# A change to a kernel

A Trainium2 kernel in Tile. Each change is traced through the code before it is run; then its result is given, and at the end why.

## The inputs

From the reference program:

~~~python
D_MODEL = 1024
BATCH = 1
SEQ = 1024
DEPTH = 1
PLE_DIM = 256
HG_HEADS = 4
HG_DK = 128
HG_DV = 128
HG_KW = HG_HEADS * HG_DK
HG_VW = HG_HEADS * HG_DV
HG_CHUNK = 64
FOX_HEADS = 8
FOX_DH = 64
FOX_W = FOX_HEADS * FOX_DH
FOX_BLOCK = 128
D_FF = ((-(-8 * D_MODEL // 3) + 255) // 256) * 256
EPS = 1e-6
OFF_HG_Q = 0
OFF_HG_F = OFF_HG_Q + HG_KW
OFF_HG_I = OFF_HG_F + HG_KW
OFF_HG_G = OFF_HG_I + HG_VW
OFF_FOX_Q = OFF_HG_G + HG_VW
OFF_FOX_K = OFF_FOX_Q + FOX_W
OFF_FOX_V = OFF_FOX_K + FOX_W
OFF_FOX_F = OFF_FOX_V + FOX_W
OFF_GATE = OFF_FOX_F + FOX_HEADS
IN_COLS = OFF_GATE + 2 * D_MODEL
kernel_name = "hgrn2_fox_gated_hybrid"
_drawn_inputs = setup_inputs
def setup_inputs(seed: int = 0) -> dict:
    key = jax.random.key(seed)
    ks = jax.random.split(key, 24)
    f32 = jnp.float32
    def w(k, shape, fan_in):
        return jax.random.normal(k, shape, f32) * (fan_in ** -0.5)
    def gain(k, shape):
        return 1.0 + 0.02 * jax.random.normal(k, shape, f32)
    return {
        "x": jax.random.normal(ks[0], (BATCH, SEQ, D_MODEL), f32),
        "p": jax.random.normal(ks[1], (DEPTH, BATCH, SEQ, PLE_DIM), f32),
        "norm_mix_g": gain(ks[2], (DEPTH, D_MODEL)),
        "w_in": w(ks[3], (DEPTH, D_MODEL, IN_COLS), D_MODEL),
        "hg_lb_logits": 0.1 * jax.random.normal(ks[4], (DEPTH + 1, HG_KW), f32),
        "hg_onorm_g": gain(ks[5], (DEPTH, HG_DV)),
        "fox_f_bias": jax.random.uniform(ks[6], (DEPTH, FOX_HEADS), f32, minval=1.0, maxval=4.0),
        "fox_q_norm_g": gain(ks[7], (DEPTH, FOX_DH)),
        "fox_k_norm_g": gain(ks[8], (DEPTH, FOX_DH)),
        "w_branch_a": w(ks[9], (DEPTH, HG_VW, D_MODEL), HG_VW),
        "w_branch_b": w(ks[10], (DEPTH, FOX_W, D_MODEL), FOX_W),
        "w_out": w(ks[11], (DEPTH, D_MODEL, D_MODEL), D_MODEL),
        "norm_ffn_g": gain(ks[12], (DEPTH, D_MODEL)),
        "w_ffn_gate": w(ks[13], (DEPTH, D_MODEL, D_FF), D_MODEL),
        "w_ffn_up": w(ks[14], (DEPTH, D_MODEL, D_FF), D_MODEL),
        "w_ffn_down": w(ks[15], (DEPTH, D_FF, D_MODEL), D_FF),
        "norm_ple_g": gain(ks[16], (DEPTH, D_MODEL)),
        "w_ple_gate": w(ks[17], (DEPTH, D_MODEL, D_MODEL), D_MODEL),
        "w_ple_proj": w(ks[18], (DEPTH, PLE_DIM, D_MODEL), PLE_DIM),
    }
def setup_inputs(seed=0):
    import zlib
    import numpy as np
    out = dict(_drawn_inputs(seed))
    spreads = {}
    factors = {'norm_mix_g': 5.052,
     'hg_lb_logits': 8.0,
     'hg_onorm_g': 7.57,
     'fox_q_norm_g': 8.0,
     'fox_k_norm_g': 8.0,
     'norm_ffn_g': 14.751,
     'norm_ple_g': 200.0,
     'w_ple_gate': 22.848,
     'p': 8.0,
     'w_ple_proj': 8.0}
    for name, (base, spread) in spreads.items():
        noise = np.random.default_rng([zlib.crc32(name.encode()), seed]).standard_normal(out[name].shape)
        drawn = base * np.exp(spread * noise) if base else spread * noise
        out[name] = __import__('jax').numpy.asarray(drawn.astype(out[name].dtype))
    for name, factor in factors.items():
        out[name] = (out[name] * factor).astype(out[name].dtype)
    return out
~~~

## The kernel

This version passes the check below. Parts that the changes do not touch are left out, as marked.

~~~python
import math
from contextlib import ExitStack
import numpy as np
import concourse.bass as bass
import concourse.tile as tile
from concourse import mybir
F32 = mybir.dt.float32
R = mybir.dt.float32r
U8 = mybir.dt.uint8
BF = mybir.dt.bfloat16
AF = mybir.ActivationFunctionType
ALU = mybir.AluOpType
AX = mybir.AxisListType
PSUM = bass.MemoryType.PSUM
DRAM = bass.MemoryType.DRAM
P = 128
T = 1024
D = 1024
KT = D // P
HALF = 512
D_FF = 2816
NFF = D_FF // P
HG_HEADS = 4
PAIRS = 4
# ... lines 25 to 29 left out
U_IN = 0
N_IN = 44
U_BR = U_IN + N_IN
U_OUT = U_BR + 8
U_GATE = U_OUT + 8
U_UP = U_GATE + NFF
U_DOWN = U_UP + NFF
U_PG = U_DOWN + NFF
U_PP = U_PG + 8
N_UNITS = U_PP + 2
# ... lines 40 to 49 stand in the diff
    act = nc.scalar.activation
    tt = nc.vector.tensor_tensor
    stt = nc.vector.scalar_tensor_tensor
    ptt = nc.gpsimd.tensor_tensor
    pts = nc.gpsimd.tensor_scalar
    mm = nc.tensor.matmul
    const = ctx.enter_context(tc.tile_pool(name="const", bufs=1))
    xpool = ctx.enter_context(tc.tile_pool(name="xpool", bufs=32))
    wpool = ctx.enter_context(tc.tile_pool(name="wpool", bufs=3))
    psum = ctx.enter_context(tc.tile_pool(name="psum", bufs=2, space=PSUM))
    dram = ctx.enter_context(tc.tile_pool(name="dram", bufs=1, space=DRAM))
    def bank(tag, bufs):
        return psum.tile([P, HALF], F32, tag=tag, bufs=bufs, name=f"ps_{tag}")
    zbank = lambda: bank("z", 3)
# ... lines 64 to 70 stand in the diff
    neghalf = cf[:, C_NH:C_NH + 32]
    sm = cf[:, C_SM:C_SM + N_SM]
    splits = {}
    def prep(u, pool=None, tag="w", bufs=None):
        if u in splits:
            return
        pl = pool or wpool
        raw = wpool.tile([P, D], F32, tag="raw", bufs=2, name="wraw")
        dma(raw, wts[u])
        hi = pl.tile([P, D], R, tag=tag + "hi", name="whi", bufs=bufs)
        lo = pl.tile([P, D], R, tag=tag + "lo", name="wlo", bufs=bufs)
# ... lines 82 to 95 stand in the diff
    order += [U_PG + j for j in range(8)]
    pos = {u: i for i, u in enumerate(order)}
    def weight(u, ahead=2):
        for i in range(pos[u], min(pos[u] + ahead + 1, len(order))):
            if (order[i] < U_GATE) == (u < U_GATE):
                prep(order[i])
        return splits.pop(u)
    def mm3(ps, w, x, k, first, last):
        mm(ps, w[0], x[0], start=first, stop=False)
        mm(ps, w[0], x[1], start=False, stop=False)
        mm(ps, w[1], x[0], start=False, stop=last)
    def project(u, xs, banks):
        hi, lo = weight(u)
# ... lines 109 to 113 left out
    def split_scaled(src, gain, h):
        hi = xpool.tile([P, HALF], R, tag="x", name="xhi")
        lo = xpool.tile([P, HALF], R, tag="x", name="xlo")
        act(hi, src, AF.Copy if gain is None else AF.Identity,
            scale=1.0 if gain is None else gain)
        if gain is None:
            tt(lo, src, hi.bitcast(F32), ALU.subtract)
        else:
            stt(lo, src, gain, hi.bitcast(F32), ALU.mult, ALU.subtract)
        return hi, lo
# ... lines 124 to 128 left out
    def rms_stats(acc, bank):
        ps = bank()
        for b in range(8):
            mm(ps[:, b:b + 1], acc[:, b * P:(b + 1) * P], ones1, start=True, stop=True)
        nat = const.tile([P, 8], F32, tag="nat", name="nat")
        r8 = const.tile([P, 8], F32, tag="r8", name="r8")
        nc.vector.tensor_scalar(nat, ps[:, 0:8], 1.0 / D, EPS, ALU.mult, ALU.add)
        ptt(r8, nat, neghalf[:, 0:8], ALU.pow)
        return r8
    def rms_spread(r8, bank):
        rb = const.tile([P, T], F32, tag="rb", name="rb")
        for h in range(2):
            pr = bank()
            broadcast_rows(r8, h, pr)
            nc.scalar.copy(rb[:, h * HALF:(h + 1) * HALF], pr)
        return rb
    hv = lambda t, h: t[:, h * HALF:(h + 1) * HALF]
# ... lines 146 to 152 stand in the diff
    page = lambda tag, bufs=None: hg.tile([P, T], F32, tag=tag, bufs=bufs, name=tag)
# ... lines 154 to 189 stand in the diff
    lm = const.tile([P, 4], F32, name="lm")
    tt(lm, sm[:, S_LB:S_LB + 4], sm[:, S_LB + 4:S_LB + 8], ALU.max)
    tt(le.rearrange("p (a b) -> p a b", a=2),
       sm[:, S_LB:S_LB + 8].rearrange("p (a b) -> p a b", a=2),
       lm.unsqueeze(1).broadcast_to([P, 2, 4]), ALU.subtract)
    act(le, le, AF.Exp)
    tt(lm, le[:, 0:4], le[:, 4:8], ALU.add)
    nc.vector.reciprocal(lm, lm)
    tt(lb, le[:, 0:4], lm, ALU.mult)
    nc.vector.tensor_scalar(oml, lb, -1.0, 1.0, ALU.mult, ALU.add)
    gq8 = const.tile([P, 1], F32, name="gq8")
    nc.vector.tensor_scalar(gq8, sm[:, S_GQ:S_GQ + 1], 0.125, None, ALU.mult)
    def zproj(u, dst=None):
        hi, lo = weight(u)
        if dst is None:
            z = zpool.tile([P, T], F32, tag="z", name="z")
            dst = [hv(z, 0), hv(z, 1)]
        else:
            z = None
        for h in range(2):
            ps = zbank()
            for k in range(KT):
                s = slice(k * P, (k + 1) * P)
                mm3(ps, (hi[:, s], lo[:, s]), hT[h][k], k, k == 0, k == KT - 1)
                run_deferred()
                if k == KT - 1:
                    tt(dst[h], ps, hv(rb, h), ALU.mult)
                yield
        return z
    deferred = []
    stream = []
    debt = [0.0]
    def defer(n, fn):
        deferred.append([n, fn])
# ... lines 224 to 228 left out
    def fill(n):
        debt[0] += n
        while debt[0] >= 1 and stream:
            debt[0] -= 1
            if next(stream[0], stream) is stream:
                stream.pop(0)
    def drain():
        debt[0] = 0.0
        while stream:
            fill(1)
        while deferred:
            deferred.pop(0)[1]()
# ... lines 241 to 281 stand in the diff
        nc.vector.tensor_scalar(Fp, Fp, oml[:, h:h + 1], lb[:, h:h + 1], ALU.mult, ALU.add)
        M = zpool.tile([P, T], F32, tag="z", name="M")
        nc.vector.tensor_scalar(M, Fp, TINY, BIG, ALU.is_lt, ALU.mult)
        stt(b, M, 1.0, Fp, ALU.max, ALU.mult)
        act(b, b, AF.Ln)
        stt(b, M, -64.0 * math.log(2.0) / BIG, b, ALU.mult, ALU.add)
        for c in range(8):
            cs = slice(c * P, (c + 1) * P)
# ... lines 290 to 366 stand in the diff
            ps = mbank()
# ... lines 368 to 374 stand in the diff
        Qh = E
        ptt(Qh, Qp, E, ALU.mult)
        st = [None]
        for g in range(2):
            fill(3 * rate)
            ps = mbank()
# ... lines 381 to 387 stand in the diff
                if c == 0:
                    nc.vector.tensor_copy(s, ps[:, 0:P])
                else:
                    stt(s, st[c], el[:, c:c + 1], ps[:, q * P:(q + 1) * P], ALU.mult, ALU.add)
# ... lines 392 to 397 stand in the diff
            fill(4 * rate)
            o = abank()
            ob.append(o)
# ... lines 401 to 409 stand in the diff
        fill(3 * rate)
        pst = mbank()
        for c in range(8):
            mm(pst[:, c:c + 1], sqs_[c // 4][:, (c % 4) * P:(c % 4 + 1) * P], ones1, start=True,
               stop=True)
        nc.vector.tensor_scalar(nat, pst[:, 0:8], 1.0 / P, EPS, ALU.mult, ALU.add)
        ptt(r8, nat, neghalf[:, 0:8], ALU.pow)
        fill(6 * rate)
        for g in range(2):
            pr = mbank()
            broadcast_rows(r8, g, pr)
            y = w2()
# ... lines 422 to 427 stand in the diff
        raws[pr].append(z)
    crow = dram.tile([16, T], F32, name="crow")
    def fox_gates():
        wfr = w2()[:, 0:64]
        dma(wfr, wf_in)
        wfs = w2().bitcast(R)[:, 0:320].rearrange("p (k c) -> p k c", c=40)
        nc.gpsimd.memset(wfs.bitcast(F32), 0.0)
        wfv = wfr.rearrange("p (k c) -> p k c", c=8)
        nc.scalar.copy(wfs[:, :, 0:8], wfv)
        tt(wfs[:, :, 32:40], wfv, wfs[:, :, 0:8].bitcast(F32), ALU.subtract)
# ... lines 438 to 451 left out
        act(c2, c2, AF.Exp, scale=-1.0)
        act(c2, c2, AF.Ln, bias=1.0)
        nc.vector.tensor_scalar(c1, c1, 0.0, -1.0, ALU.min, ALU.mult)
        tt(c1, c1, c2, ALU.add)
        one8 = cf[0:8, C_ONE:C_ONE + 1].broadcast_to([8, T])
        nc.vector.tensor_tensor_scan(c2, one8, c1, 0.0, ALU.mult, ALU.add)
        chi = page("G")[0:8].bitcast(R)
        clo = c1.bitcast(R)
        nc.scalar.copy(chi, c2)
        tt(clo, c2, chi.bitcast(F32), ALU.subtract)
        dma(crow[0:8], chi.bitcast(F32))
        dma(crow[8:16], clo.bitcast(F32))
# ... lines 464 to 498 stand in the diff
    fx = fstack.enter_context(tc.tile_pool(name="fx", bufs=2, side="right", reuse_waits="tile"))
    f2 = lambda dt=F32: fx.tile([P, HALF], dt, tag="w2", bufs=4, name="w2")
    fb = lambda t: t.bitcast(F32)
    QA = [fx.tile([P, T], R, tag=f"QA{i}", bufs=1, name="QA") for i in range(2)]
# ... lines 503 to 515 stand in the diff
        sqs = [f2(), f2()]
        for h in range(2):
            act(sqs[h], hv(z, h), AF.Square)
        fill(n)
        pst = mbank()
        for c in range(8):
            mm(pst[:, 2 * c:2 * c + 2], sqs[c // 4][:, (c % 4) * P:(c % 4 + 1) * P], blk2,
               start=True, stop=True)
        nat = const.tile([P, 16], F32, tag="nat16", name="nat16")
        r16 = const.tile([P, 16], F32, tag="r16", name="r16")
# ... lines 526 to 530 left out
    def fox_norm(pr, i):
        z = raws[pr][i]
        rx = staged[pr, i]
        hi = fx.tile([P, T], R, tag="stg", bufs=2, name="hi")
        lo = z.bitcast(R)
        gain = gq8 if i == 0 else sm[:, S_GK:S_GK + 1]
# ... lines 537 to 547 left out
    def fox_place(pr):
        qhi, qlo = staged.pop((pr, 0))
        khi, klo = staged.pop((pr, 1))
        for a in range(2):
            s = slice(a * 64, a * 64 + 64)
            hd = pr * 2 + a
            dma(fb(QA[a][0:64]), fb(qhi[s]))
            dma(fb(KA[a][0:64]), fb(khi[s]))
            dma(fb(KA[a][64:65]), crow[hd:hd + 1])
            dma(fb(KA[a][65:66]), crow[8 + hd:9 + hd])
        for a in range(2):
            s = slice(a * 64, a * 64 + 64)
            dma(fb(QB[a][0:64]), fb(qlo[s]))
            dma(fb(QB[a][64:128]), fb(qhi[s]))
# ... lines 562 to 579 stand in the diff
        fill(9)
        u = const.tile([P, 16], F32, tag="u", name="u")
        u2 = const.tile([P, 8], F32, tag="u2", name="u2")
        for a in range(2):
            for b in range(8):
                tb = slice(b * P, (b + 1) * P)
                for g in range(1 if b < 4 else 2):
                    s1 = min((g + 1) * HALF, (b + 1) * P)
                    n = s1 - g * HALF
                    ps = mbank()
# ... lines 590 to 607 left out
        for a in range(2):
            for i, t in enumerate((uh, ul)):
                dma(fb(QA[a][66 + i:67 + i]), fb(t[a * 8:a * 8 + 8]))
        fill(6)
        LAG = 3
        count = 0
        late = []
        for h in range(2):
            av = [abank(), abank()]
            nblk = 4 * (h + 1)
# ... lines 618 to 627 stand in the diff
                n = t1 - t0
                sb = slice(i * P, (i + 1) * P)
                for a in range(2):
                    ps = mbank()
                    diag = i * P >= h * HALF
                    mm(ps[:, 0:n], KA[a][0:68, sb], QA[a][0:68, t0:t1], start=True, stop=False)
                    mm(ps[:, 0:n], KB[a][:, sb], QB[a][:, t0:t1], start=False, stop=not diag)
                    if diag:
                        mm(ps[:, 0:P], identb, mtr, start=False, stop=True)
                    p = fx.tile([P, HALF], F32, tag="p", bufs=2, name="p")
                    ph = fx.tile([P, HALF], R, tag="ph", bufs=3, name="ph")
                    pl = fx.tile([P, HALF], R, tag="pl", bufs=3, name="pl")
# ... lines 640 to 668 left out
    gates = {}
    def gate_project(j, ab, pool):
        if pool is zpool:
            t = yield from zproj(28 + ab * 8 + j)
            gates[j, ab] = [hv(t, 0), hv(t, 1)]
        else:
            t = [pool.tile([P, HALF], F32, tag=f"g{h}", name="g") for h in range(2)]
            yield from zproj(28 + ab * 8 + j, t)
            gates[j, ab] = t
    stream.append(fox_project(1, 0))
    fox_stats(0, 0, 4)
    fox_stats(0, 1, 4)
    fox_norm(0, 0)
    fill(4)
# ... lines 683 to 701 stand in the diff
        f()
    fstack.close()
    gstack = ExitStack()
# ... lines 705 to 729 stand in the diff
                for k in range(4):
                    kk = ab * 4 + k
                    s = slice(kk * P, (kk + 1) * P)
                    mm3(b2[ab], (hi[:, s], lo[:, s]), yT[h][kk], k, k == 0, k == 3)
            ga, gb = gates[j, 0][h], gates[j, 1][h]
            act(ga, ga, AF.Sigmoid)
            act(gb, gb, AF.Sigmoid)
            t1 = tp.tile([P, HALF], F32, tag="t1", name="t1")
            t2 = tp.tile([P, HALF], F32, tag="t2", name="t2")
# ... lines 739 to 750 left out
    xq = qstack.enter_context(tc.tile_pool(name="xq", bufs=10, side="right", reuse_waits="tile"))
    ostack = ExitStack()
    op = ostack.enter_context(tc.tile_pool(name="op", bufs=3, side="right", reuse_waits="tile"))
# ... lines 754 to 774 left out
    def out_project(j):
        t = op.tile([P, T], F32, tag="x1", bufs=3, name="x1")
        dma(t, xT[j * P:(j + 1) * P, :])
        banks = [zbank(), zbank()]
# ... lines 779 to 812 left out
    acc = const.tile([P, T], F32, tag="rb", name="acc")
# ... lines 814 to 822 left out
    xb = bstack.enter_context(tc.tile_pool(name="xb", bufs=14, reuse_waits="tile"))
# ... lines 824 to 827 left out
    ap = astack.enter_context(tc.tile_pool(name="ap", bufs=2, reuse_waits="tile"))
# ... lines 829 to 852 left out
        (hi, lo), half = w
        ps = (zbank, mbank)[n % 2]()
# ... lines 855 to 861 left out
    bp = astack.enter_context(tc.tile_pool(name="bp", bufs=8, reuse_waits="tile"))
    for f in range(NFF):
# ... lines 864 to 870 left out
        if f == 0:
            r8 = rms_stats(acc, abank)
        tt(u2, block(f + 1, w["s2"], fB["t2"]), p1, ALU.add)
        if f == 0:
            rb = rms_spread(r8, abank)
# ... lines 876 to 894 left out
    x1p = ctx.enter_context(tc.tile_pool(name="x1p", bufs=8, side="right", reuse_waits="tile"))
    dq = ctx.enter_context(tc.tile_pool(name="dq", bufs=4, reuse_waits="tile"))
    dp = ctx.enter_context(tc.tile_pool(name="dp", bufs=3, reuse_waits="tile"))
    hp = [[], []]
    x1 = []
    acc = const.tile([P, T], F32, tag="rb", name="acc")
# ... lines 901 to 908 left out
    def down_operands(half, f):
        if half == 0 and f < 2:
            raw = hv(wpool.tile([P, D], F32, tag="raw", bufs=2, name="dr"), 0)
            hi = hv(wpool.tile([P, D], R, tag="whi", name="dhi"), 0)
            lo = hv(wpool.tile([P, D], R, tag="wlo", name="dlo"), 0)
        else:
            raw = dp.tile([P, HALF], F32, tag="dr", name="dr")
            hi = dp.tile([P, HALF], R, tag="dhi", name="dhi")
            lo = dp.tile([P, HALF], R, tag="dlo", name="dlo")
# ... lines 918 to 930 left out
                                       dq.tile([P, HALF], R, tag="ph", name="ph"),
                                       dq.tile([P, HALF], R, tag="pl", name="pl")))
# ... lines 933 to 940 left out
    for n, (half, f) in enumerate(todo):
        w, a = ready.pop(0)
        first, last = n % NFF == 0, n % NFF == NFF - 1
        if first:
            banks = [[zbank(), zbank()], [zbank(), mbank()], [mbank(), mbank()], [abank(), abank()]]
# ... lines 946 to 973 left out
    for j in range(8):
# ... lines 975 to 979 left out
        if j == 0:
            rb = rms_spread(rms_stats(acc, mbank), mbank)
# ... lines 982 to 989 left out
def _tiles(w):
    k, n = w.shape
    return w.reshape(k // P, P, n // P, P).transpose(2, 1, 0, 3).reshape(n // P, P, k)
def _constants():
    c = np.zeros((P, C_SM), np.float32)
    i = np.arange(P)
    c[:, C_ID:C_ID + P] = np.eye(P)
    c[:, C_ONE] = 1.0
    c[0:64, C_BLK] = 1.0
    c[64:128, C_BLK + 1] = 1.0
    c[:, C_NH:C_NH + 32] = -0.5
# ... lines 1001 to 1008 stand in the diff
def kernel(**inputs):
    import concourse.bacc as _bacc
    from concourse.bass_utils import run_bass_kernel_spmd as _run
    a = {k: np.asarray(v) for k, v in inputs.items()}
    col = lambda v: v.reshape(-1, P).T
    w_in = a["w_in"][0]
    big = np.concatenate([w_in[:, 0:3584], w_in[:, 3592:]], axis=1)
    br = np.concatenate([a["w_branch_a"][0], a["w_branch_b"][0]], axis=0)
    units = np.concatenate(
# ... lines 1018 to 1023 stand in the diff
    sm[:, S_MIX:S_MIX + 8] = col(a["norm_mix_g"][0])
    sm[:, S_FFN:S_FFN + 8] = col(a["norm_ffn_g"][0])
    sm[:, S_PLE:S_PLE + 8] = col(a["norm_ple_g"][0])
    sm[:, S_LB:S_LB + 4] = col(a["hg_lb_logits"][0])
    sm[:, S_LB + 4:S_LB + 8] = col(a["hg_lb_logits"][1])
    sm[:, S_ON] = a["hg_onorm_g"][0]
    sm[:, S_GQ] = np.concatenate([a["fox_q_norm_g"][0]] * 2)
    sm[:, S_GK] = np.concatenate([a["fox_k_norm_g"][0]] * 2)
    sm[0:8, S_FB] = a["fox_f_bias"][0]
# ... lines 1033 to 1038 left out
    args = [nc.dram_tensor(k, v.shape, mybir.dt.from_np(v.dtype), kind="ExternalInput").ap()
            for k, v in arrays.items()]
    args.append(nc.dram_tensor("outT", (D, T), F32, kind="ExternalOutput").ap())
# ... lines 1042 to 1045 left out
~~~

## The check

Each version is built for the chip and then run in the instruction-level simulator with its race detector on. The run must end, and the outputs must be finite and agree with the reference within bounds. A version can fail by a data race, a semaphore race, a deadlock, NaN or inf, wrong values, a read of memory that it has not written, or a refusal by the build. The simulator fills memory that was never written with NaN and refuses most reads of bytes that still belong to an earlier tile. Tile gives a tile its slot at its first write; tiles of one tag take their slots in the order in which the code first writes them, while other ready work may be reordered; a deadlock over slots is found when the kernel is built.

## Change 1, to the kernel above

~~~diff
--- before.py
+++ after.py
@@ -40,10 +40,11 @@
 C_ID, C_ONE, C_BLK, C_NH, C_SM = 0, 128, 129, 131, 163
 S_MIX, S_FFN, S_PLE, S_LB, S_ON, S_GQ, S_GK, S_FB = 0, 8, 16, 24, 32, 33, 34, 35
 N_SM = 36
-NS = PAIRS + 2
+GATES_BEFORE = (6, 7, 17, 17, 18, 18, 18, 19, 19)
+NS = len(GATES_BEFORE) + 3
 NZ = 3
 N_CONST = C_SM + N_SM
-M_DIAG, M_NAT, M_TR, N_MASK = 448, 576, 704, 832
+M_NAT, M_DIAG, M_TR, N_MASK = 896, 1024, 1280, 1408
 def layer(ctx, tc, xT, pT, wts, wf_in, consts, masks, outT):
     nc = tc.nc
     dma = nc.sync.dma_start
@@ -64,7 +65,7 @@
     mbank = lambda: bank("m", 3)
     abank = lambda: bank("a", 2)
     cf = const.tile([P, N_CONST], F32, name="cf")
-    cm = const.tile([P, 7 * 64 + P], U8, name="cm")
+    cm = const.tile([P, 7 * P + 2 * P], U8, name="cm")
     ident = cf[:, C_ID:C_ID + P]
     ones1 = cf[:, C_ONE:C_ONE + 1]
     blk2 = cf[:, C_BLK:C_BLK + 2]
@@ -82,14 +83,14 @@
         nc.scalar.copy(hi, raw)
         tt(lo, raw, hi.bitcast(F32), ALU.subtract)
         splits[u] = (hi, lo)
-    order = []
-    for h in range(HG_HEADS):
-        order += [4 + h, h, 8 + h, 12 + h]
+    order = [8, 9, 10, 11, 4, 0, 24, 25, 26, 27]
+    for h in range(1, HG_HEADS):
+        order += [4 + h, h] + ([12] if h == 1 else []) + [12 + h]
     for pr in range(PAIRS):
-        order += [16 + pr, 20 + pr, 24 + pr]
+        order += [16 + pr, 20 + pr]
     gorder = [(j, ab) for j in range(8) for ab in range(2)]
     zorder = [28 + ab * 8 + j for j, ab in gorder]
-    for n in (17, 18, 18, 19):
+    for n in GATES_BEFORE:
         order.insert(order.index(n), zorder.pop(0))
     order += zorder
     order += [U_BR + j for j in range(8)] + [U_OUT + j for j in range(8)]
@@ -146,7 +147,7 @@
     order_pe = tc.manual_schedule(engines={mybir.EngineType.PE})
     order_pe.__enter__()
     zstack = ExitStack()
-    zpool = zstack.enter_context(tc.tile_pool(name="zpool", bufs=4, side="right"))
+    zpool = zstack.enter_context(tc.tile_pool(name="zpool", bufs=3, side="right"))
     dma(cf, consts)
     hstack = ExitStack()
     hg = hstack.enter_context(tc.tile_pool(name="hg", bufs=2, side="right"))
@@ -154,36 +155,65 @@
     w2 = lambda: hg.tile([P, HALF], F32, tag="w2", bufs=4, name="w2")
     def halves(t):
         return [hv(t, 0), hv(t, 1)]
+    def skew(t, off, *dims):
+        return bass.AP(t.tensor, t.offset + off, [list(t.ap[0])] + [list(d) for d in dims])
     hT = [[], []]
+    hR = []
     acc = const.tile([P, T], F32, tag="rb", name="acc")
-    first = [[zbank(), zbank()], [zbank(), abank()]]
+    def v_banks():
+        return [zbank() for _ in range(3)] + [mbank() for _ in range(3)] + [abank() for _ in range(2)]
+    def v_products(u, kk, k, banks, odd):
+        hi, lo = splits[u]
+        w = slice(kk * HALF, (kk + 1) * HALF)
+        for c in range(8):
+            if odd and c % 2:
+                cs = slice((c // 2) * P, (c // 2 + 1) * P)
+                xh, xl = hR[k]
+            else:
+                cs = slice((c % 4) * P, (c % 4 + 1) * P)
+                xh, xl = hT[c // 4][k]
+            mm(banks[c], xh[:, cs], hi[:, w], start=k == 0, stop=False)
+            mm(banks[c], xh[:, cs], lo[:, w], start=False, stop=False)
+            mm(banks[c], xl[:, cs], hi[:, w], start=False, stop=k == KT - 1)
+    vb = v_banks()
     prep(order[0])
     for k in range(KT):
-        xr = zpool.tile([P, T], F32, tag="z", name="xr") if k < 4 else page("GV"[k // 6])
+        xr = zpool.tile([P, T], F32, tag="z", name="xr") if k % 6 < 3 else page("w4", 3)
         dma(xr, xT[k * P:(k + 1) * P, :])
-        if k < 2:
-            prep(order[k + 1])
-        for h in range(2):
-            hT[h].append(split_scaled(hv(xr, h), sm[:, S_MIX + k:S_MIX + k + 1], h))
-        for i in range(2):
-            hi, lo = splits[order[i]]
-            ks = slice(k * P, (k + 1) * P)
-            for h in range(2):
-                mm3(first[i][h], (hi[:, ks], lo[:, ks]), hT[h][k], k, k == 0, k == KT - 1)
+        if k % 2 and k + 1 < KT:
+            prep(order[(k + 1) // 2])
+        gain = sm[:, S_MIX + k:S_MIX + k + 1]
+        for h in range(2):
+            hT[h].append(split_scaled(hv(xr, h), gain, h))
+        pg = page("FQGb"[k // 2]).bitcast(R)
+        back = xr.rearrange("p (q r t) -> p q r t", q=4, r=2)[:, :, 1, ::-1]
+        hi, lo = [hv(pg, h).rearrange("p (q t) -> p q t", q=4) for h in range(2)]
+        act(hi, back, AF.Identity, scale=gain)
+        stt(lo, back, gain, hi.bitcast(F32), ALU.mult, ALU.subtract)
+        hR.append((hv(pg, 0), hv(pg, 1)))
+        v_products(order[k // 2], k % 2, k, vb, True)
         act(xr if k else acc, xr, AF.Square)
         if k:
             (ptt if k % 2 else tt)(acc, acc, xr, ALU.add)
-    for i in range(2):
-        splits.pop(order[i])
-    mf = zpool.tile([P, T], F32, tag="z", name="mf")
-    dma(mf[:, 0:N_MASK], masks)
-    nc.vector.tensor_copy(cm, mf[:, 0:M_NAT])
+    for u in order[0:4]:
+        splits.pop(u)
+    vraw = []
+    for c in range(8):
+        t = w2() if c < 4 else hg.tile([P, HALF], F32, tag=("Kt", "Qt")[c % 2], name="vraw")
+        (nc.scalar.copy if c % 2 else nc.vector.tensor_copy)(t, vb[c])
+        vraw.append(t)
+    mfa = zpool.tile([P, T], F32, tag="z", name="mfa")
+    dma(mfa, masks[:, 0:T])
+    mfb = zpool.tile([P, T], F32, tag="z", name="mfb")
+    dma(mfb[:, 0:N_MASK - T], masks[:, T:N_MASK])
+    nc.vector.tensor_copy(cm[:, 0:7 * P], mfa[:, 0:7 * P])
+    nc.vector.tensor_copy(cm[:, 7 * P:9 * P], mfb[:, 0:2 * P])
     identb = const.tile([P, P], BF, name="identb")
     nc.vector.tensor_copy(identb, ident)
     mnat = const.tile([P, P], BF, name="mnat")
-    nc.vector.tensor_copy(mnat, mf[:, M_NAT:M_NAT + P])
+    nc.vector.tensor_copy(mnat, mfa[:, M_NAT:M_NAT + P])
     mtr = const.tile([P, P], BF, name="mtr")
-    nc.vector.tensor_copy(mtr, mf[:, M_TR:M_TR + P])
+    nc.vector.tensor_copy(mtr, mfb[:, M_TR - T:M_TR - T + P])
     lb = const.tile([P, 4], F32, name="lb")
     oml = const.tile([P, 4], F32, name="oml")
     le = const.tile([P, 8], F32, name="le")
@@ -241,41 +271,23 @@
         debt[0] = 0.0
     ya = dram.tile([HALF, T], F32, name="ya")
     yb = dram.tile([HALF, T], F32, name="yb")
-    S = hg.tile([P, 8, P], F32, tag="S", bufs=1, name="S")
-    Kf = [hg.tile([P, T], F32, tag=f"Kt{i}", bufs=1, name="Kt") for i in range(2)]
+    S = hg.tile([P, T], F32, tag="S", bufs=1, name="S")
     nc.gpsimd.memset(S, 0.0)
-    for t in Kf:
-        nc.gpsimd.memset(t, 0.0)
-    def hg_project(h, out):
+    kcol = lambda c: slice((c % 2 * 4 + c // 2) * P, (c % 2 * 4 + c // 2 + 1) * P)
+    chunks = lambda t: t.rearrange("p (q r t) -> p q r t", q=4, r=2)
+    parity = lambda t: t.rearrange("p (r q t) -> p r q t", q=4, r=2)
+    def hg_project(h):
         Fp, Qp = page("F"), page("Q")
-        if h:
-            yield from zproj(4 + h, halves(Fp))
-            for i, _ in enumerate(zproj(h, halves(Qp))):
-                if i == 2 * KT - 1:
-                    out.append([Fp, Qp, None, None, page("b")])
-                yield
-            zv = yield from zproj(8 + h)
-        else:
-            out.append([Fp, Qp, None, None, page("b")])
-            zv = zpool.tile([P, T], F32, tag="z", name="z")
-            for i, t in enumerate((Fp, Qp)):
-                for g in range(2):
-                    tt(hv(t, g), first[i][g], hv(rb, g), ALU.mult)
-            for g in range(2):
-                tt(hv(zv, g), third[g], hv(rb, g), ALU.mult)
+        yield from zproj(4 + h, halves(Fp))
+        for i, _ in enumerate(zproj(h, halves(Qp))):
+            if i == 2 * KT - 1:
+                heads.append([Fp, Qp, page("b")])
+            yield
+    def hg_project_gate(h):
         Gp = page("G")
-        Vp = page("V").rearrange("p (a b) -> p a b", b=P)
-        out[h][2:4] = Vp, Gp
-        def turn_v(g):
-            ps = mbank()
-            for q in range(4):
-                c = g * 4 + q
-                nc.tensor.transpose(ps[:, q * P:(q + 1) * P], zv[:, c * P:(c + 1) * P], ident)
-            nc.scalar.copy(Vp[:, g * 4:g * 4 + 4, :].rearrange("p a b -> p (a b)"), ps)
-        defer(4, lambda: turn_v(0))
-        defer(7, lambda: turn_v(1))
+        gain.append(Gp)
         yield from zproj(12 + h, halves(Gp))
-    def hg_decay(h, Fp, Qp, Vp, Gp, b):
+    def hg_decay(h, Fp, Qp, b):
         act(Fp, Fp, AF.Sigmoid)
         t = zpool.tile([P, T], F32, tag="z", name="t")
         act(t, Qp, AF.Sigmoid)
@@ -290,77 +302,79 @@
             nc.vector.tensor_tensor_scan(b[:, cs], ones1.broadcast_to([P, P]), b[:, cs], 0.0,
                                          ALU.mult, ALU.add)
         ptt(Qp, Qp, t, ALU.mult)
+        K = page("K", 1)
+        bK = page("bK", 1)
+        for r in range(2):
+            d = 1 if r == 0 else -1
+            nc.scalar.copy(parity(bK)[:, r], chunks(b)[:, :, r, ::d])
+            pts(parity(K)[:, r], chunks(Fp)[:, :, r, ::d], -1.0, 1.0, ALU.mult, ALU.add)
+        return K, bK
     def hg_gain(Gp):
         t = zpool.tile([P, T], F32, tag="z", name="t")
         act(t, Gp, AF.Sigmoid)
         stt(Gp, Gp, sm[:, S_ON:S_ON + 1], t, ALU.mult, ALU.mult)
-    def hg_mix(rate, h, Fp, Qp, Vp, Gp, b):
-        K = page("K", 1)
-        pts(K, Fp, -1.0, 1.0, ALU.mult, ALU.add)
+    def hg_mix(rate, h, K, bK, Fp, Qp, b):
         for li, hf in enumerate(LEVELS):
             nb = T // (2 * hf)
-            bv = b.rearrange("p (n w) -> p n w", w=2 * hf)
-            Kv = K.rearrange("p (n w) -> p n w", w=2 * hf)
+            n4 = 256 // hf
             Qv = Qp.rearrange("p (n w) -> p n w", w=2 * hf)
+            Kt = hg.tile([P, HALF], F32, tag="Kt", name="Kt")
             Qt = hg.tile([P, HALF], F32, tag="Qt", name="Qt")
             Qtv = Qt.rearrange("p (n w) -> p n w", w=hf)
             if hf > 1:
-                r = bv[:, :, hf - 1:hf].broadcast_to([P, nb, hf])
+                bv = b.rearrange("p (n w) -> p n w", w=2 * hf)
                 d1 = w2()
-                d1v = d1.rearrange("p (n w) -> p n w", w=hf)
-                ptt(d1v, r, bv[:, :, 0:hf], ALU.subtract)
+                ptt(d1.rearrange("p (r n w) -> p r n w", r=2, w=hf),
+                    skew(bK, hf - 1, [HALF + 1, 2], [2 * hf, n4], [0, hf]),
+                    skew(bK, 0, [HALF + hf, 2], [2 * hf, n4], [1, hf]), ALU.subtract)
                 act(d1, d1, AF.Exp)
-                Kt = Kf[li % 2]
-                Ktv = Kt.rearrange("p (n w) -> p n w", w=2 * hf)
-                tt(Ktv[:, :, 0:hf], Kv[:, :, 0:hf], d1v, ALU.mult)
+                tt(skew(Kt, 0, [hf, 2], [2 * hf, n4], [1, hf]),
+                   skew(K, 0, [HALF + hf, 2], [2 * hf, n4], [1, hf]),
+                   d1.rearrange("p (r n w) -> p r n w", r=2, w=hf), ALU.mult)
                 d2 = w2()
-                d2v = d2.rearrange("p (n w) -> p n w", w=hf)
-                tt(d2v, bv[:, :, hf:2 * hf], r, ALU.subtract)
+                ptt(d2.rearrange("p (n w) -> p n w", w=hf), bv[:, :, hf:2 * hf],
+                    bv[:, :, hf - 1:hf].broadcast_to([P, nb, hf]), ALU.subtract)
                 act(d2, d2, AF.Exp)
-                tt(Qtv, Qv[:, :, hf:2 * hf], d2v, ALU.mult)
+                tt(Qtv, Qv[:, :, hf:2 * hf], d2.rearrange("p (n w) -> p n w", w=hf), ALU.mult)
             else:
-                Kt = K
+                nc.scalar.copy(skew(Kt, 0, [1, 2], [2, 256]), skew(K, 0, [HALF + 1, 2], [2, 256]))
                 Fv = Fp.rearrange("p (n w) -> p n w", w=2)
                 tt(Qtv, Qv[:, :, 1:2], Fv[:, :, 1:2], ALU.mult)
             fill((9 if li == 0 else 4) * rate)
             ps = mbank()
-            for c in range(8):
-                mm(ps[:, c * 64:(c + 1) * 64], Kt[:, c * P:(c + 1) * P],
-                   Qt[:, c * 64:(c + 1) * 64], start=True, stop=True)
-            m1 = cm[:, li * 64:(li + 1) * 64]
-            n1 = 64 // hf
-            Sv = S.rearrange("p a (n w) -> p a n w", w=2 * hf)
-            psv = ps.rearrange("p (a n w) -> p a n w", a=8, w=hf)
-            mv = m1.rearrange("p (n w) -> p n w", w=hf)
-            if n1 == 1:
-                nc.vector.copy_predicated(Sv[:, :, 0, hf:2 * hf],
-                                          m1.unsqueeze(1).broadcast_to([P, 8, 64]), psv[:, :, 0, :])
-            elif hf == 1:
-                nc.vector.copy_predicated(Sv[:, :, :, 1],
-                                          m1.unsqueeze(1).broadcast_to([P, 8, 64]), psv[:, :, :, 0])
+            for q in range(4):
+                qs = slice(q * P, (q + 1) * P)
+                mm(ps[:, qs], Kt[:, qs], Qt[:, qs], start=True, stop=True)
+            n2 = P // hf
+            mask = cm[:, li * P:(li + 1) * P]
+            if hf > 1:
+                nc.vector.copy_predicated(skew(S, hf, [256, 4], [2 * hf, n2], [1, hf]),
+                                          skew(mask, 0, [0, 4], [hf, n2], [1, hf]),
+                                          ps.rearrange("p (q n w) -> p q n w", q=4, w=hf))
             else:
-                nc.vector.copy_predicated(Sv[:, :, :, hf:2 * hf],
-                                          mv.unsqueeze(1).broadcast_to([P, 8, n1, hf]), psv)
-        E = page("w4", 3)
-        act(E, b, AF.Exp)
-        Dk = page("w4", 3)
-        b8 = b.rearrange("p (a c) -> p a c", c=P)
-        ptt(Dk.rearrange("p (a c) -> p a c", c=P), b8[:, :, P - 1:P].broadcast_to([P, 8, P]), b8,
-            ALU.subtract)
-        act(Dk, Dk, AF.Exp)
-        tt(Dk, K, Dk, ALU.mult)
-        hg_gain(Gp)
-        if h + 1 < HG_HEADS:
-            hg_decay(h + 1, *heads[h + 1])
+                nc.vector.copy_predicated(skew(S, 1, [256, 4], [2, P]), skew(mask, 0, [0, 4], [1, P]),
+                                          ps.rearrange("p (q n) -> p q n", q=4))
         for g in range(2):
             fill(2 * rate)
             ps = mbank()
             for q in range(4):
-                c = slice((g * 4 + q) * P, (g * 4 + q + 1) * P)
-                mm(ps[:, q * P:(q + 1) * P], K[:, c], Qp[:, c], start=True, stop=True)
-            nc.vector.copy_predicated(S[:, g * 4:g * 4 + 4, :],
-                                      cm[:, M_DIAG:M_DIAG + P].unsqueeze(1).broadcast_to([P, 4, P]),
-                                      ps.rearrange("p (a b) -> p a b", b=P))
+                c = g * 4 + q
+                mm(ps[:, q * P:(q + 1) * P], K[:, kcol(c)], Qp[:, c * P:(c + 1) * P], start=True,
+                   stop=True)
+            nc.vector.copy_predicated(hv(S, g).rearrange("p (a b) -> p a b", a=2),
+                                      cm[:, 7 * P:9 * P].unsqueeze(1).broadcast_to([P, 2, 2 * P]),
+                                      ps.rearrange("p (a b) -> p a b", a=2))
+        Vp = page("V", 1)
+        dma(Vp, vhd[h])
+        E = page("w4", 3)
+        act(E, b, AF.Exp)
+        Dk = page("w4", 3)
+        ptt(parity(Dk), skew(bK, P - 1, [HALF + 1 - P, 2], [P, 4], [0, P]), parity(bK), ALU.subtract)
+        act(Dk, Dk, AF.Exp)
+        tt(Dk, K, Dk, ALU.mult)
+        nxt = None
+        if h + 1 < HG_HEADS:
+            nxt = hg_decay(h + 1, *heads[h + 1])
         KH = hg.tile([P, 8, P], F32, tag="w4", bufs=3, name="KH")
         for g in range(2):
             fill(2 * rate)
@@ -368,7 +382,7 @@
             n = 4 if g == 0 else 3
             for q in range(n):
                 c = g * 4 + q
-                nc.tensor.transpose(ps[:, q * P:(q + 1) * P], Dk[:, c * P:(c + 1) * P], ident)
+                nc.tensor.transpose(ps[:, q * P:(q + 1) * P], Dk[:, kcol(c)], ident)
             nc.scalar.copy(KH[:, g * 4:g * 4 + n, :].rearrange("p a b -> p (a b)"), ps[:, 0:n * P])
         el = const.tile([P, 8], F32, tag="el", name="el")
         nc.vector.tensor_copy(el, E.rearrange("p (a c) -> p a c", c=P)[:, :, P - 1])
@@ -381,7 +395,7 @@
             n = 4 if g == 0 else 3
             for q in range(n):
                 c = g * 4 + q
-                mm(ps[:, q * P:(q + 1) * P], KH[:, c, :], Vp[:, c, :], start=True, stop=True)
+                mm(ps[:, q * P:(q + 1) * P], KH[:, c, :], Vp[:, c * P:(c + 1) * P], start=True, stop=True)
             for q in range(n):
                 c = g * 4 + q
                 s = hg.tile([P, P], F32, tag="st", bufs=8, name="st")
@@ -392,6 +406,8 @@
                 st.append(s)
         nat = const.tile([P, 8], F32, tag="nat", name="nat")
         r8 = const.tile([P, 8], F32, tag="r8", name="r8")
+        Gp = gain[h]
+        hg_gain(Gp)
         ob = []
         sqs_ = []
         for g in range(2):
@@ -401,9 +417,10 @@
             for q in range(4):
                 c = g * 4 + q
                 os_ = o[:, q * P:(q + 1) * P]
-                mm(os_, Vp[:, c, :], S[:, c, :], start=True, stop=c == 0)
+                cs = slice(c * P, (c + 1) * P)
+                mm(os_, Vp[:, cs], S[:, cs], start=True, stop=c == 0)
                 if c:
-                    mm(os_, st[c], Qh[:, c * P:(c + 1) * P], start=False, stop=True)
+                    mm(os_, st[c], Qh[:, cs], start=False, stop=True)
             sq = w2()
             act(sq, o, AF.Square)
             sqs_.append(sq)
@@ -422,6 +439,7 @@
             tt(y, ob[g], hv(Gp, g), ALU.mult)
             tt(y, y, pr, ALU.mult)
             dma(ya[h * P:(h + 1) * P, g * HALF:(g + 1) * HALF], y)
+        return nxt
     raws = {pr: [] for pr in range(PAIRS)}
     def fox_project(pr, i):
         z = yield from zproj(16 + 4 * i + pr)
@@ -464,35 +482,72 @@
     gd = dram.tile([NS * P, T], F32, name="gd")
     def gate_spill(n, pool):
         j, ab = gorder[n]
-        t = [pool.tile([P, HALF], F32, tag="gst", bufs=2, name="gst") for h in range(2)]
+        t = [pool.tile([P, HALF], F32, tag="w2", bufs=4, name="gst") for h in range(2)]
         for i, _ in enumerate(zproj(28 + ab * 8 + j, t)):
             if i % KT == KT - 1:
                 h = i // KT
                 dma(gd[n * P:(n + 1) * P, h * HALF:(h + 1) * HALF], t[h])
             yield
-    third = [abank(), mbank()]
-    hi, lo = weight(order[2])
-    for h in range(2):
-        for k in range(KT):
-            ks = slice(k * P, (k + 1) * P)
-            mm3(third[h], (hi[:, ks], lo[:, ks]), hT[h][k], k, k == 0, k == KT - 1)
-        if h == 0:
-            r8 = rms_stats(acc, mbank)
-    rb = rms_spread(r8, mbank)
-    heads = []
-    stream.append(hg_project(0, heads))
-    drain()
-    hg_decay(0, *heads[0])
+    vhd = dram.tile([HG_HEADS, P, T], F32, name="vhd")
+    vfd = dram.tile([2, PAIRS, P, T], F32, name="vfd")
+    Fp, Qp = page("F"), page("Q")
+    tiles = [(order[4], Fp), (order[5], Qp)]
+    banks = []
+    for i, (u, t) in enumerate(tiles):
+        hi, lo = weight(u)
+        for h in range(2):
+            ps = zbank() if len(banks) < 3 else mbank()
+            banks.append(ps)
+            for k in range(KT):
+                ks = slice(k * P, (k + 1) * P)
+                mm3(ps, (hi[:, ks], lo[:, ks]), hT[h][k], k, k == 0, k == KT - 1)
+            if i == 0 and h == 0:
+                r8 = rms_stats(acc, mbank)
+            if i == 0 and h == 1:
+                rb = rms_spread(r8, abank)
+                back = mbank()
+                mm(back[:, 0:8], mfb[:, P:2 * P], r8, start=True, stop=True)
+                rr = const.tile([P, 8], F32, name="rr")
+                nc.vector.tensor_copy(rr, r8)
+                nc.vector.tensor_copy(rr[:, 1::2], back[:, 1:8:2])
+    for i, (u, t) in enumerate(tiles):
+        for h in range(2):
+            tt(hv(t, h), banks[2 * i + h], hv(rb, h), ALU.mult)
+    for c in range(8):
+        pts(vraw[c], vraw[c], rr[:, c:c + 1], 1.0, ALU.mult, ALU.mult)
+        dma(vhd[:, :, c * P:(c + 1) * P].rearrange("a p v -> p a v"),
+            vraw[c].rearrange("p (a v) -> p a v", a=HG_HEADS))
+    heads = [[Fp, Qp, page("b")]]
+    gain = []
+    kb = hg_decay(0, *heads[0])
+    vb = v_banks()
+    for i, u in enumerate(order[6:10]):
+        splits[u] = weight(u)
+        for kk in range(2):
+            v_products(u, kk, 2 * i + kk, vb, False)
+        splits.pop(u)
+    for c in range(8):
+        hi, lo = halves((page("V", 1) if c % 3 == 2 else page("G")).bitcast(R))
+        act(hi, vb[c], AF.Identity, scale=r8[:, c:c + 1])
+        stt(lo, vb[c], r8[:, c:c + 1], hi.bitcast(F32), ALU.mult, ALU.subtract)
+        for i, t in enumerate((hi, lo)):
+            dma(vfd[i, :, :, c * P:(c + 1) * P].rearrange("a p v -> p a v"),
+                t.bitcast(F32).rearrange("p (a v) -> p a v", a=PAIRS))
     for h in range(HG_HEADS):
         if h + 1 < HG_HEADS:
-            stream.append(hg_project(h + 1, heads))
+            stream.append(hg_project(h + 1))
+            if h == 0:
+                stream.append(hg_project_gate(0))
+            stream.append(hg_project_gate(h + 1))
+            if h:
+                stream.append(gate_spill(h - 1, hg))
         else:
             stream.append(fox_project(0, 0))
             stream.append(fox_gates())
-            for i in range(1, 3):
-                stream.append(fox_project(0, i))
-            stream.append(gate_spill(0, hg))
-        hg_mix(1 if h + 1 < HG_HEADS else 1.25, h, *heads[h])
+            stream.append(fox_project(0, 1))
+            for n in (2, 3):
+                stream.append(gate_spill(n, hg))
+        kb = hg_mix(1 if h + 1 < HG_HEADS else 1.25, h, *kb, *heads[h])
         drain()
     hstack.close()
     fstack = ExitStack()
@@ -503,13 +558,13 @@
     KA = [fx.tile([P, T], R, tag=f"KA{i}", bufs=1, name="KA") for i in range(2)]
     QB = [fx.tile([P, T], R, tag=f"QB{i}", bufs=1, name="QB") for i in range(2)]
     KB = [fx.tile([P, T], R, tag=f"KB{i}", bufs=1, name="KB") for i in range(2)]
-    VH = fx.tile([P, 8, 192], R, tag="VH", bufs=1, name="VH")
-    VL = fx.tile([P, 8, 192], R, tag="VL", bufs=1, name="VL")
+    VH = fx.tile([P, 8 * 192], R, tag="VH", bufs=1, name="VH")
+    VL = fx.tile([P, 8 * 192], R, tag="VL", bufs=1, name="VL")
     for i in range(2):
         nc.gpsimd.memset(fb(QA[i][64:96, :]), 1.0)
         nc.gpsimd.memset(fb(KA[i][64:96, :]), 1.0)
-    nc.gpsimd.memset(fb(VH[:, :, 64:128]), 1.0)
-    nc.gpsimd.memset(fb(VL[:, :, 64:128]), 0.0)
+    nc.gpsimd.memset(fb(VH).rearrange("p (n w) -> p n w", w=192)[:, :, 64:128], 1.0)
+    nc.gpsimd.memset(fb(VL).rearrange("p (n w) -> p n w", w=192)[:, :, 64:128], 0.0)
     staged = {}
     def fox_stats(pr, i, n=0):
         z = raws[pr][i]
@@ -562,18 +617,13 @@
             dma(fb(KB[a][0:64]), fb(khi[s]))
             dma(fb(KB[a][64:128]), fb(klo[s]))
     def fox_values(pr):
-        zv = raws[pr][2]
-        for g in range(2):
-            ps = mbank()
-            for q in range(4):
-                c = g * 4 + q
-                nc.tensor.transpose(ps[:, q * P:(q + 1) * P], zv[:, c * P:(c + 1) * P], ident)
-            psv = ps.rearrange("p (a b c) -> p a b c", a=4, b=2)
-            for a in range(2):
-                s = slice(a * 128, a * 128 + 64)
-                vh = VH[:, g * 4:g * 4 + 4, s]
-                nc.scalar.copy(vh, psv[:, :, a, :])
-                tt(VL[:, g * 4:g * 4 + 4, s], psv[:, :, a, :], fb(vh), ALU.subtract)
+        for i, t in enumerate((VH, VL)):
+            src = vfd[i, pr]
+            f = fb(t)
+            dma(f[:, 0:64], src[:, 0:64])
+            dma(f[:, 1472:1536], src[:, 960:1024])
+            dma(f[:, 128:1472].rearrange("p (n w) -> p n w", w=192)[:, :, 0:P],
+                src[:, 64:960].rearrange("p (n w) -> p n w", w=P))
     def fox_mix(pr, steps, before):
         fox_place(pr)
         fox_values(pr)
@@ -618,10 +668,10 @@
             pend = []
             def weigh():
                 i, a, off, n, ph, pl = pend.pop(0)
-                vs = slice(a * 64, a * 64 + P)
-                mm(av[a][:, off:], VH[:, i, vs], ph[:, 0:n], start=i == 0, stop=False)
-                mm(av[a][:, off:], VL[:, i, vs], ph[:, 0:n], start=False, stop=False)
-                mm(av[a][:, off:], VH[:, i, vs], pl[:, 0:n], start=False, stop=i == nblk - 1)
+                vs = slice(i * 192 + a * 64, i * 192 + a * 64 + P)
+                mm(av[a][:, off:], VH[:, vs], ph[:, 0:n], start=i == 0, stop=False)
+                mm(av[a][:, off:], VL[:, vs], ph[:, 0:n], start=False, stop=False)
+                mm(av[a][:, off:], VH[:, vs], pl[:, 0:n], start=False, stop=i == nblk - 1)
             for i in range(nblk):
                 t0 = max(i * P, h * HALF)
                 t1 = (h + 1) * HALF
@@ -683,19 +733,21 @@
     fox_norm(0, 1)
     drain()
     late = []
+    ng = 4
     for pr in range(PAIRS):
         steps = {}
+        for i in range(1 if pr == 0 else 0, 2 if pr + 1 < PAIRS else 0):
+            stream.append(fox_project(pr + 1, i))
+        for n in range((3, 2, 2, 1)[pr]):
+            stream.append(gate_spill(ng, fx))
+            ng += 1
         if pr + 1 < PAIRS:
-            for i in range(1 if pr == 0 else 0, 3):
-                stream.append(fox_project(pr + 1, i))
             nx = pr + 1
             steps = {12: lambda: fox_stats(nx, 0), 15: lambda: fox_norm(nx, 0),
                      18: lambda: fox_stats(nx, 1), 21: lambda: fox_norm(nx, 1)}
         else:
             for j, ab in gorder[NS:NS + NZ]:
                 stream.append(gate_project(j, ab, zpool))
-        for n in (1, 2) if pr == 0 else (pr + 2,):
-            stream.insert(-NZ if pr + 1 == PAIRS else 4, gate_spill(n, fx))
         late = fox_mix(pr, steps, late)
         drain()
     for f in late:
@@ -705,25 +757,36 @@
     gp = gstack.enter_context(tc.tile_pool(name="gp", bufs=16, reuse_waits="tile"))
     tstack = ExitStack()
     tp = tstack.enter_context(tc.tile_pool(name="tp", bufs=2, side="right", reuse_waits="tile"))
-    for n, (j, ab) in enumerate(gorder[:NS]):
-        gates[j, ab] = [gp.tile([P, HALF], F32, tag=f"g{h}", name="g") for h in range(2)]
-        for h in range(2):
-            dma(gates[j, ab][h], gd[n * P:(n + 1) * P, h * HALF:(h + 1) * HALF])
+    ys = {}
+    def load_y(n):
+        h, k = n // 8, n % 8
+        t = tp.tile([P, HALF], F32, tag="y", bufs=NY, name="y")
+        dma(t, (ya if k < 4 else yb)[k % 4 * P:(k % 4 + 1) * P, h * HALF:(h + 1) * HALF])
+        ys[n] = t
+    NY = 6
+    for n in range(NY):
+        load_y(n)
     for j, ab in gorder[NS + NZ:]:
         stream.append(gate_project(j, ab, gp))
     drain()
     order_pe.__exit__(None, None, None)
     yT = [[], []]
-    for k in range(8):
-        src = ya if k < 4 else yb
-        kk = k % 4
-        t = tp.tile([P, T], F32, tag="y", bufs=2, name="y")
-        dma(t, src[kk * P:(kk + 1) * P, :])
-        for h in range(2):
-            yT[h].append(split_scaled(hv(t, h), None, h))
+    for n in range(16):
+        yT[n // 8].append(split_scaled(ys.pop(n), None, n // 8))
+        if n + NY < 16:
+            load_y(n + NY)
+    def load_gates(j):
+        for n in range(2 * j, min(2 * j + 2, NS)):
+            t = [gp.tile([P, HALF], F32, tag=f"g{h}", name="g") for h in range(2)]
+            for h in range(2):
+                dma(t[h], gd[n * P:(n + 1) * P, h * HALF:(h + 1) * HALF])
+            gates[gorder[n]] = t
+    load_gates(0)
+    load_gates(1)
     mT = [[], []]
     for j in range(8):
         hi, lo = weight(U_BR + j)
+        load_gates(j + 2)
         for h in range(2):
             b2 = [zbank(), zbank()]
             for ab in range(2):
@@ -1001,8 +1064,9 @@
     m = np.zeros((P, N_MASK), np.float32)
     for li, hf in enumerate(LEVELS):
         col = np.arange(64)
-        m[:, li * 64:(li + 1) * 64] = (i[:, None] // (2 * hf) == col[None, :] // hf) & (i[:, None] % (2 * hf) < hf)
-    m[:, M_DIAG:M_DIAG + P] = np.eye(P)
+        a = (i[:, None] // (2 * hf) == col[None, :] // hf) & (i[:, None] % (2 * hf) < hf)
+        m[:, li * P:(li + 1) * P] = np.concatenate([a, a[::-1]], axis=1)
+    m[:, M_DIAG:M_DIAG + 2 * P] = np.concatenate([np.eye(P), np.eye(P)[::-1]], axis=1)
     m[:, M_NAT:M_NAT + P] = np.where(i[None, :] > i[:, None], NEG, 0.0)
     m[:, M_TR:M_TR + P] = np.where(i[:, None] > i[None, :], NEG, 0.0)
     return c, m
@@ -1018,6 +1082,9 @@
         [_tiles(big), _tiles(br), _tiles(a["w_out"][0]), _tiles(a["w_ffn_gate"][0]),
          _tiles(a["w_ffn_up"][0]), a["w_ffn_down"][0].reshape(NFF, P, D),
          _tiles(a["w_ple_gate"][0]), a["w_ple_proj"][0].reshape(2, P, D)], axis=0)
+    for u, c in ((8, 1024), (24, 3072)):
+        v = w_in[:, c:c + HALF].reshape(4, 2, P, HALF).transpose(0, 2, 1, 3)
+        units[U_IN + u:U_IN + u + 4] = v.reshape(4, P, D)
     wf = w_in[:, 3584:3592].reshape(KT, P, 8).transpose(1, 0, 2).reshape(P, 64)
     c, m = _constants()
     sm = np.zeros((P, N_SM), np.float32)
~~~

### Trace

1. Hunks in order.
   - Constants: `GATES_BEFORE`, `NS` = 12; masks 128 wide per level, `N_MASK` 1408.
   - `cm` becomes [128, 1152] U8.
   - `order` starts with the V units 8–11; gate units are inserted at new places.
   - `zpool` goes from 4 to 3 slots.
   - Prologue: V is computed directly into eight PSUM banks, using reversed copies `hR` in pages F, Q, G, b; `vraw` sits in tags w2, Kt, Qt; `mfa`/`mfb` are in tag z.
   - `hg_project` is split: the gate moves to `hg_project_gate`, its page kept in `gain`.
   - `hg_decay` returns `K`, `bK`; `hg_mix` packs chunk pairs through `skew`; V returns from `vhd`; `hg_gain` moves later.
   - Spills use tag w2; `vhd`, `vfd`, `rr` are new; the stream lists change.
   - Fox: `VH`/`VL` flat, loaded from `vfd`; spill counts 3, 2, 2, 1.
   - Tail: `load_y` (6 slots), `load_gates`. Host: new masks and V units.

2. PSUM in the prologue. `v_banks` takes 3 z, 3 m and 2 a, which is every bank, one group each with `start=k == 0`. The `vraw` copies empty them. Then F and Q take z, z, z, m; the statistics take m, the spread a, a, and `back` m. The m tag needs three in total, which it has. PE order is code order, and each evacuation depends only on earlier PE work. This closes.

3. Mask offsets. Seven levels × 128 = 896 = `M_NAT`, so `mfa[:, M_NAT:M_NAT + P]` ends at 1024. `mfb` starts at column 1024: 0–255 hold the diagonal and its flip, 256–383 hold `M_TR`. `mfb[:, P:2 * P]` is the flip, so `back` is `r8` reversed over partitions, and `rr[:, 1::2]` takes it for the odd chunks. This is consistent with `hR`.

4. `skew` by numbers, hf = 64. `bK` with offset 63 and [513, 2]: r = 0 reads column 63, the last token of the even first half; r = 1 reads 576 = 512 + 64, where token 63 lies after reversal. The subtrahend [576, 2] starts at 576 for r = 1, which is the reversed first half. `Kt` takes 64 + 64 columns per pair. For hf = 1, `K` at 513 + 2n is the reversed first element. The `Dk` reference is 127 for r = 0 and 127 + 385 = 512 for r = 1, the reversed last token. Masks `[a, a[::-1]]` agree. The arithmetic closes.

5. Is the weight order still the order of use? `GATES_BEFORE` puts z0 before 6, while head 1's stream uses 6, 2, 14, z0. So z0 is prepared early and holds one of three slots; 14 waits for 6's slot, whose matmuls need nothing of 14. `weight` of z0 then prepares 6 and 2 again, unused. Slots come from a free pool, so this costs time, but no cycle appears. From z2 onward both orders agree: 16, 20, z2, z3, 17, 21, z4, z5, z6.

6. Single-slot tags. The next `K` and `bK` are written in `hg_decay(h + 1)`, after `tt(Dk, K, Dk, ALU.mult)`, the old tiles' last read. `V` is reloaded only in the next mix. `z` in mix 3: two fox tiles plus one `t` make three. None of these blocks.

7. New read of `gain[h]` for h = 0: has gate unit 12 been written completely by then? For h = 0 the stream is `hg_project(1)`, `hg_project_gate(0)`, `hg_project_gate(1)`; no drain occurs between the append and the read inside `hg_mix(0)`. Progress is therefore the sum of the `fill` calls, at rate 1 and a debt starting at 0.

8. Stream lengths. `zproj` yields once per `k` in each of two halves: 16 yields. The evacuation `tt(dst[h], ps, hv(rb, h), ALU.mult)` runs only at `k == KT - 1`, hence in its 8th and 16th steps. `hg_project(1)` has 32 yields plus one call that finds the end (`if next(stream[0], stream) is stream`), which `debt[0] -= 1` also charges: calls 1–33. `hg_project_gate(0)` therefore occupies calls 34–49: half 0 is evacuated in call 41, half 1 in call 49.

9. Calls before `hg_gain`. Levels: 9 + 6 × 4 = 33 (seven levels, fixed by the 7·128 mask columns). Diagonal: 2 × 2, giving 37. `KH`: 2 × 2, giving 41. States: `fill(3 * rate)` twice, giving 47. Then come `nat`, `r8`, `Gp = gain[h]`, `hg_gain(Gp)`, with no fill between. The `fill(4 * rate)` of the output loop stands after it. `heads[1]` is appended in call 32, so the decay at 37 is safe.

10. At 47 calls gate 0 has made 14 steps: half 0 is written, half 1 is at k = 5 with its sums still in PSUM. `act(t, Gp, AF.Sigmoid)` reads all 1024 columns of the new `G` tile, and columns 512–1023 have not been written under that tile. The slot was taken by the half-0 write; its other half still holds bytes of an earlier `G` page, an `hR` copy or an fp32r V temporary. Could Tile reorder the later write ahead? Dependencies follow traced order, so call 49's `tt` is a write after this read. `stt(Gp, ...)` then writes the half, and call 49 overwrites it with the raw gate, so the values would be wrong as well.

11. Could a hidden line close it? The bodies of `zproj`, `fill`, `hg_decay`'s relevant lines and `hg_mix` up to this read are printed; `run_deferred` writes no gate here, since nothing defers one any more. For h = 1, 2, 3 the gate was finished by the preceding `drain()`, so only head 0 fails.

12. Remaining places. Spills number 1 + 1 + 2 + 3 + 2 + 2 + 1 = 12 = `NS`. `load_y` runs n = 0–5, then n + 6 up to 15. `load_gates` covers pairs up to 11. In the V store 64 + 1344 + 64 columns are placed, and the middle ones are 7 × 192 with 128 used. No fault there.

13. Ranking: the read of the unwritten half of head 0's gate page is certain on every schedule and comes before any comparison of outputs. The early z0 weight is only a delay. The forecast is a refused read of bytes not written in that tile; wrong values would follow if it were let through.

Verdict before the run: it reads memory that it has not written, or goes out of bounds (chance of passing: 5 in 100).

### Result

The version read memory that it had not written, or went out of bounds.

~~~text
RuntimeError: Attempt to read data for sbuf tensor G_1164 (id: 166) accessed memory that's potentially conflicting with
  - G_929 (line 154, 
~~~

## Trying a fix

Step 10 already found this fault. `G_1164` is head 0's gate page, read by `hg_gain(Gp)` after 47 calls instead of 49; `G_929`, made by `page` at line 154, is an earlier tile there. The rest is cut. `hg_gain` must follow the output loop's fills.

~~~diff
--- before.py
+++ after.py
@@ -407,6 +407,4 @@
         nat = const.tile([P, 8], F32, tag="nat", name="nat")
         r8 = const.tile([P, 8], F32, tag="r8", name="r8")
-        Gp = gain[h]
-        hg_gain(Gp)
         ob = []
         sqs_ = []
@@ -425,4 +423,6 @@
             act(sq, o, AF.Square)
             sqs_.append(sq)
+        Gp = gain[h]
+        hg_gain(Gp)
         fill(3 * rate)
         pst = mbank()
~~~

Two `fill(4 * rate)` calls raise head 0's count from 47 to 55, past call 49, and `Gp` is first used only by the later `y` products. Heads 1 to 3 are complete anyway. The temporary `t` is now written later, but in mix 3 two fox tiles and `t` still fit three slots. The main risk is an independent fault in the fox or tail code that this early stop hid. Chance of passing: 80 in 100.

The patched version passed the check.

The run confirms that `hg_gain(Gp)` came too early; the patched version was not run on a chip. The patch cures the fault and keeps the change. "`hg_gain` must follow the output loop's fills" is too strong: the loop's first fill already gives 51, and `fill(4 * rate)` in the states loop would give exactly 49.

## Why change 1 failed

The deciding rule is the check's: the simulator refuses most reads of bytes that still belong to an earlier tile. Before the change, `hg_project(0, heads)` wrote head 0's gate too, and the `drain()` before `hg_decay(0, *heads[0])` finished it.

The values on a chip would be wrong too (not run): `hg_gain` works on stale bytes in half the columns, and call 49 then overwrites its product there with the raw gate, which the `y` products read.

The trace in hindsight. The forecast was right, with the real cause. Steps 7 to 10 decided it, and their counts recount exactly.

Step 10 left the old page open between "an `hR` copy or an fp32r V temporary"; six V temporaries follow the two `hR` pages on `G`, so the latter is likely.

Step 11's claim about `run_deferred` rests partly on left-out lines, though the deferrals of `turn_v` are visibly removed. Its "any more" is loose: `turn_v` wrote V pages, never a gate.

The patched version differs only in where the gain is applied, so it keeps the early z0 preparation of step 5, and its pass settles that this is no deadlock, neither over slots at the build nor in the simulator. The skew and mask arithmetic of steps 3 and 4 passed as well.

To carry over. When a change moves a tile's production into a stream advanced by counted calls, count the calls up to its last write and compare them with the calls made before the first read that covers the bytes of that write, especially on the first trip, which no earlier drain protects.
